# A change to a kernel

A Trainium2 kernel in raw Bass. Each change is traced through the code before it is run; then its result is given, and at the end why.

## The inputs

From the reference program:

~~~python
D_MODEL = 1024
BATCH = 1
SEQ = 512
DEPTH = 2
N_MIXERS = 2
N_HEADS = 8
QK_NOPE_DIM = 128
QK_ROPE_DIM = 64
V_HEAD_DIM = 128
Q_LORA_RANK = 512
KV_LORA_RANK = 256
ROPE_THETA = 10000.0
Q_BLOCK = 128
POOL_WINDOWS = (2, 4, 8, 16)
N_POOL_GROUPS = len(POOL_WINDOWS)
POOL_GROUP_DIM = D_MODEL // N_POOL_GROUPS
D_FF_DENSE = 2688
N_EXPERTS = 8
TOP_K = 2
D_FF_EXPERT = 1344
MOE_BLOCK = 256
RMS_EPS = 1e-6
N_MLA_LAYERS = (DEPTH + 1) // 2
N_POOL_LAYERS = DEPTH // 2
kernel_name = "hybrid_mla_pool_moe_decoder"
_drawn_inputs = setup_inputs
def setup_inputs(seed: int = 0) -> dict:
    key = jax.random.key(seed)
    ks = iter(jax.random.split(key, 32))
    def w(shape, fan_in):
        return jax.random.normal(next(ks), shape, jnp.float32) * (fan_in ** -0.5)
    def gain(shape):
        return 1.0 + 0.05 * jax.random.normal(next(ks), shape, jnp.float32)
    LA, LB = N_MLA_LAYERS, N_POOL_LAYERS
    x = jax.random.normal(next(ks), (BATCH, SEQ, D_MODEL), jnp.float32)
    positions = (jnp.arange(SEQ, dtype=jnp.int32)[None, :]
                 + jax.random.randint(next(ks), (BATCH, 1), 0, 1024, dtype=jnp.int32))
    return {
        "x": x,
        "positions": positions,
        "attn_norm": gain((DEPTH, D_MODEL)),
        "ffn_norm": gain((DEPTH, D_MODEL)),
        "mla_w_down": w((LA, D_MODEL, Q_LORA_RANK + KV_LORA_RANK + QK_ROPE_DIM), D_MODEL),
        "mla_q_norm": gain((LA, Q_LORA_RANK)),
        "mla_w_uq": w((LA, Q_LORA_RANK, N_HEADS * (QK_NOPE_DIM + QK_ROPE_DIM)), Q_LORA_RANK),
        "mla_kv_norm": gain((LA, KV_LORA_RANK)),
        "mla_w_ukv": w((LA, KV_LORA_RANK, N_HEADS * (QK_NOPE_DIM + V_HEAD_DIM)), KV_LORA_RANK),
        "mla_w_o": w((LA, N_HEADS * V_HEAD_DIM, D_MODEL), N_HEADS * V_HEAD_DIM),
        "pool_w": w((LB, N_POOL_GROUPS, POOL_GROUP_DIM, POOL_GROUP_DIM), POOL_GROUP_DIM),
        "pool_scale": gain((LB, D_MODEL)),
        "ffn_w_gate": w((LA, D_MODEL, D_FF_DENSE), D_MODEL),
        "ffn_w_up": w((LA, D_MODEL, D_FF_DENSE), D_MODEL),
        "ffn_w_down": w((LA, D_FF_DENSE, D_MODEL), D_FF_DENSE),
        "moe_router": w((LB, D_MODEL, N_EXPERTS), D_MODEL),
        "moe_w_gate": w((LB, N_EXPERTS, D_MODEL, D_FF_EXPERT), D_MODEL),
        "moe_w_up": w((LB, N_EXPERTS, D_MODEL, D_FF_EXPERT), D_MODEL),
        "moe_w_down": w((LB, N_EXPERTS, D_FF_EXPERT, D_MODEL), D_FF_EXPERT),
        "final_norm": gain((D_MODEL,)),
    }
def setup_inputs(seed=0):
    import zlib
    import numpy as np
    out = dict(_drawn_inputs(seed))
    spreads = {}
    factors = {'mla_q_norm': 2.741}
    for name, (base, spread) in spreads.items():
        noise = np.random.default_rng([zlib.crc32(name.encode()), seed]).standard_normal(out[name].shape)
        drawn = base * np.exp(spread * noise) if base else spread * noise
        out[name] = __import__('jax').numpy.asarray(drawn.astype(out[name].dtype))
    for name, factor in factors.items():
        out[name] = (out[name] * factor).astype(out[name].dtype)
    return out
~~~

## The kernel

This version passes the check below. Parts that the changes do not touch are left out, as marked.

~~~python
from contextlib import ExitStack
import concourse.bass as bass
import numpy as np
from concourse import mybir
F32 = mybir.dt.float32
F32R = mybir.dt.float32r
BF16 = mybir.dt.bfloat16
I32 = mybir.dt.int32
ACT = mybir.ActivationFunctionType
ALU = mybir.AluOpType
AX = mybir.AxisListType
P = 128
D = 1024
S = 512
T = S // P
KD = D // P
H = 8
NOPE = 128
ROPE = 64
# ... lines 20 to 23 left out
FF = 2688
FT = FF // P
FG = 3
FI = FT // FG
E = 8
FE = 1344
FEF = FE // P
FTAIL = FE - FEF * P
WINDOWS = (2, 4, 8, 16)
WMAX = max(WINDOWS)
GD = D // len(WINDOWS)
EPS = 1e-6
# ... lines 36 to 47 stand in the diff
UNIT = 1024
SLOTS = 8
STAGES = 8
STAGES_OWN = 6
class plan_weights:
    def __init__(self):
        self.at = {}
        flat = []
        def add(name, slots, stages, twice=()):
            for j, (slot, stage) in enumerate(zip(slots, stages)):
                flat.append(((name, j), slot, stage, 2 if j in twice else 1))
        add("down", range(8), (0, 1, 2, 3, 4, 5, 0, 1))
        for _ in range(H // 2):
            add("pair", (0, 1, 2), (2, 3, 4))
        add("wo", (3, 4, 5, 6, 7, 0, 1, 2), (5, 0, 1, 2, 3, 4, 5, 0))
# ... lines 63 to 73 stand in the diff
            back = n - last[stage] if stage in last else None
            last[stage] = n
            seen.setdefault(place, []).append((n, uses[stage], back, slot, stage))
        for place, times in seen.items():
            inner = 4 if place[0] == "step" else 1
            backs = [b for _, _, b, _, _ in times if b is not None]
            n0, u0, _, slot, stage = times[0]
            dn, du = (times[1][0] - n0, times[1][1] - u0) if len(times) > 1 else (0, 0)
            jn, ju = (times[inner][0] - n0, times[inner][1] - u0) if len(times) > inner else (0, 0)
            if place[0] == "tail":
                dn = du = 0
            self.at[place] = (n0, u0, dn, du, jn, ju, min(backs) if backs else None, slot, stage)
    def unit(self, name, j, i=0, job=0):
        n0, _, dn, _, jn, _, _, _, _ = self.at[name, j]
        return i * dn + job * jn + n0
    def landed(self, name, j, i=0, job=0):
        _, u0, _, du, _, ju, _, _, _ = self.at[name, j]
        return (i * du + job * ju + u0) * 16
    def back(self, name, j):
        return self.at[name, j][6]
    def slot(self, name, j):
        return self.at[name, j][7]
    def stage(self, name, j):
        return self.at[name, j][8]
def trunk(nc, a, out):
    plan = plan_weights()
    with ExitStack() as ctx:
        def sb(name, shape, dt=F32):
            return ctx.enter_context(nc.sbuf_tensor(name, shape, dt))
        def sem(name):
            return ctx.enter_context(nc.semaphore(name))
        bank = [ctx.enter_context(nc.psum_tensor(f"bank{b}", [P, 512], F32)) for b in range(8)]
        w_hi = sb("w_hi", [P, SLOTS, UNIT], F32R)
        w_lo = sb("w_lo", [P, SLOTS, UNIT], F32R)
        stage_own = sb("stage_own", [P, STAGES_OWN, UNIT])
        big_hi = sb("big_hi", [P, 8 * S], F32R)
        big_lo = sb("big_lo", [P, 8 * S], F32R)
        act_hi_mem = sb("act_hi_mem", [P, 6 * S], F32R)
        act_lo_mem = sb("act_lo_mem", [P, 6 * S], F32R)
        h = sb("h", [P, T, D])
        scratch = sb("scratch", [P, 9216])
        cos_t = sb("cos_t", [P, T, ROPE])
        sin_t = sb("sin_t", [P, T, ROPE])
        ident = sb("ident", [P, P])
        ident_b = sb("ident_b", [P, P], BF16)
        causal = sb("causal", [P, P], BF16)
        ones_b = sb("ones_b", [P, P], BF16)
        before_b = sb("before_b", [P, P], BF16)
        zeros = sb("zeros", [P, P])
# ... lines 123 to 128 stand in the diff
        rms = sb("rms", [P, 24])
        neg_max = sb("neg_max", [P, 8])
        row_sum = sb("row_sum", [P, 8])
        row_inv = sb("row_inv", [P, 8])
        picked = sb("picked", [P, T, E], BF16)
        gate0 = sb("gate0", [P, T])
        gate1 = sb("gate1", [P, T])
        dest = sb("dest", [P, 2 * T], I32)
        table = sb("table", [1, 32], I32)
        posi = sb("posi", [P, T], I32)
        iota_e = sb("iota_e", [P, E])
# ... lines 140 to 150 stand in the diff
        xn = view(0, T * D, T)
        junk = view(4096, 1024)
        cn = view(5120, 1792, 2)
        krope_tmp = view(6912, 128, 2)
        gain_c = view(7040, QR + KVR)
        freq = view(5120, ROPE // 2)
        posf = view(5152, T)
        angle, turns, folded, over = (view(5184 + P * n, P, T) for n in range(4))
        trig_arg = view(7808, 384).rearrange("p (a t n) -> p a t n", a=3, t=T)
        gain = view(8192, D)
        qn = view(0, 1024, 2)
        kn = view(1024, 1024, 2)
        v_nat = view(2048, 1024, T)
        qrT = view(3072, 512)
        qr_nat = view(3584, 512)
        rope_tmp = view(4096, 1024, 2)
        probs = view(5120, 2560, 2)
        probsT = view(7680, 1280)
        f_silu = view(4096, 1024, 2)
        f_act = view(5120, 1024, 2)
        xnT = view(5120, 1024, 8)
        pscale = view(6144, 1024)
        ptmp = view(7168, 512)
        route = view(7168, 1024)
        stage_more = view(0, 2048, 2)
# ... lines 176 to 183 stand in the diff
        fjunk = view(6144, 1024)
        def stage(s):
            return stage_own[:, s, :] if s < STAGES_OWN else stage_more[:, s - STAGES_OWN, :]
        xbuf = nc.dram_tensor("xbuf", (XROWS, D), F32, kind="Internal").ap()
        ybuf = nc.dram_tensor("ybuf", (JMAX * C, D), F32, kind="Internal").ap()
        landed = [sem(f"landed{s}") for s in range(STAGES)]
        x_landed = [sem(f"x_landed{t}") for t in range(T)]
        gain_landed = sem("gain_landed")
# ... lines 192 to 208 left out
        weight_lo = sem("weight_lo")
# ... lines 210 to 213 left out
        xn_ready = sem("xn_ready")
# ... lines 215 to 244 left out
        gu_done = sem("gu_done")
        silu_ready = sem("silu_ready")
        prod_ready = sem("prod_ready")
        act_hi = sem("act_hi")
        act_lo = sem("act_lo")
# ... lines 250 to 256 left out
        logits_done = sem("logits_done")
        chosen = sem("chosen")
        exp_gate = sem("exp_gate")
# ... lines 260 to 268 stand in the diff
        h_final = sem("h_final")
        out_ready = sem("out_ready")
        block = ctx.enter_context(nc.Block())
        gains = {"attn0": a["attn_norm"][0:1], "ffn0": a["ffn_norm"][0:1], "attn1": a["attn_norm"][1:2],
                 "ffn1": a["ffn_norm"][1:2], "final": a["final_norm"].rearrange("(o d) -> o d", o=1)}
# ... lines 274 to 278 left out
        m_gate, m_up = (a[n][0].rearrange("e (k p) n -> e p k n", p=P) for n in ("moe_w_gate", "moe_w_up"))
        m_down = a["moe_w_down"][0]
        @block.sync
# ... lines 282 to 288 stand in the diff
                    sp.dma_start(dst, src).then_inc(landed[s], 16)
            def cols(st, k, n):
                return st[:, 0:k * n].rearrange("p (k n) -> p k n", k=k)
            def x_in(t):
                sp.dma_start(h[:, t, :], a["x"][0, t * P:(t + 1) * P, :]).then_inc(x_landed[t], 16)
            def rows(name, k):
                load(name, k, lambda st: [(st[:, 0:rows_of[name].shape[1]], rows_of[name][k * P:(k + 1) * P, :])])
# ... lines 296 to 305 left out
            with sp.Fori(0, H // 2) as pair:
# ... lines 307 to 324 left out
            sp.wait_ge(routed, 1)
            sp.wait_ge(scattered, 16 * 2 * T)
            jobs = sp.value_load(table[0:1, 0:1], min_val=E, max_val=JMAX)
            with sp.Fori(0, jobs) as job:
                e = sp.value_load(table[0:1, bass.ds(job + 1, 1)], min_val=0, max_val=E - 1)
                e_next = sp.value_load(table[0:1, bass.ds(job + 2, 1)], min_val=0, max_val=E - 1)
                def columns(w, ee, off):
                    return w[bass.ds(ee, 1), :, :, bass.ds(off, P)].rearrange("o p k n -> p (o k) n")
                def down_rows(off, n=P):
                    return m_down[bass.ds(e, 1), bass.ds(off, n), :].rearrange("o p n -> p (o n)")
                with sp.Fori(0, (FEF - 2) // 2) as i:
                    for s in range(2):
                        off = i * (2 * P) + s * P
                        load("step", 3 * s, lambda st: [(st, down_rows(off))], i, job)
                        load("step", 3 * s + 1, lambda st: [(cols(st, 8, P), columns(m_gate, e, off + 2 * P))], i, job)
                        load("step", 3 * s + 2, lambda st: [(cols(st, 8, P), columns(m_up, e, off + 2 * P))], i, job)
                load("tail", 0, lambda st: [(st, down_rows((FEF - 2) * P))], 0, job)
                load("tail", 1, lambda st: [(cols(st, 8, P)[:, :, q * FTAIL:(q + 1) * FTAIL],
                                             expert_cols(w, e, FEF, FTAIL)) for q, w in enumerate((m_gate, m_up))], 0, job)
                load("tail", 2, lambda st: [(st, down_rows((FEF - 1) * P))], 0, job)
                load("tail", 3, lambda st: [(st[0:FTAIL, :], down_rows(FEF * P, FTAIL))], 0, job)
                for j, (w, f) in enumerate(((m_gate, 0), (m_up, 0), (m_gate, 1), (m_up, 1))):
                    load("tail", 4 + j, lambda st: [(cols(st, 8, P), expert_cols(w, e_next, f))], 0, job)
            for done in out_stored:
                sp.wait_ge(done, 16 * T // 2)
        @block.gpsimd
        def _(pool):
            steps = [0]
            def link(ins):
# ... lines 354 to 357 left out
            pool.dma_start(gain, gains["attn0"].partition_broadcast(P).rearrange("p o d -> p (o d)")).then_inc(gain_landed, 16)
            pool.dma_start(posi[:, :], a["positions"].rearrange("o (t p) -> p (o t)", p=P),
                           allow_slow_non_contiguous=True).then_inc(pos_landed, 16)
            pool.dma_start(freq, a["rope_freq"].partition_broadcast(P).rearrange("p o d -> p (o d)")
                           ).then_inc(freq_landed, 16)
            pool.dma_start(gain_c[:, 0:QR], a["mla_q_norm"].partition_broadcast(P).rearrange("p o d -> p (o d)")
                           ).then_inc(gainc_landed, 16)
            pool.dma_start(gain_c[:, QR:], a["mla_kv_norm"].partition_broadcast(P).rearrange("p o d -> p (o d)")
# ... lines 366 to 396 left out
            for n, w in enumerate(WINDOWS):
# ... lines 398 to 400 left out
                    link(g.affine_select(out=m[:, n, :], in_=m[:, n, :], compare_op=ALU.is_ge, fill=0.0, base=w - 1,
                                         pattern=[[-1, width]], channel_multiplier=1))
                link(g.tensor_tensor(band[:, n, 0:P], band[:, n, 0:P], ident[:, :], ALU.subtract))
# ... lines 404 to 410 stand in the diff
                               ).then_inc(zero_stored, 16)
            pool.wait_ge(pv_done, H)
            pool.wait_ge(pT_dve, H)
            pool.wait_ge(xn_ready, T)
            pool.dma_start(gain, gains["ffn0"].partition_broadcast(P).rearrange("p o d -> p (o d)")).then_inc(gain_landed, 16)
            pool.wait_ge(xn_ready, 2 * T)
            pool.dma_start(gain, gains["attn1"].partition_broadcast(P).rearrange("p o d -> p (o d)")).then_inc(gain_landed, 16)
            pool.dma_start(pscale, a["pool_scale"].partition_broadcast(P).rearrange("p o d -> p (o d)")
# ... lines 419 to 426 stand in the diff
                pool.indirect_dma_start(out=xbuf, out_offset=bass.IndirectOffsetOnAxis(ap=dest[:, c:c + 1], axis=0),
                                        in_=xn[:, c % T, :], in_offset=None).then_inc(scattered, 16)
            pool.wait_ge(scattered, 16 * 2 * T)
            pool.sem_inc(yn_free, 1)
            pool.dma_start(xg, xbuf[0:C, :].rearrange("(k p) n -> p k n", p=CH)).then_inc(xg_landed, 16)
            jobs = pool.value_load(table[0:1, 0:1], min_val=E, max_val=JMAX)
            with pool.Fori(0, jobs) as job:
                pool.wait_ge(xT_done, job + 1)
                pool.dma_start(xg, xbuf[bass.ds(job * C + C, C), :].rearrange("(k p) n -> p k n", p=CH)
                               ).then_inc(xg_landed, 16)
                pool.wait_ge(y_ready, job + 2)
                pool.dma_start(ybuf[bass.ds(job * C, C), :].rearrange("(k p) n -> p k n", p=CH), yn
# ... lines 439 to 446 stand in the diff
                for k in range(2):
                    pool.indirect_dma_start(out=y_in[:, 2 * (t % 2) + k, :], out_offset=None, in_=ybuf,
                                            in_offset=bass.IndirectOffsetOnAxis(ap=dest[:, k * T + t:k * T + t + 1], axis=0)
                                            ).then_inc(y_gathered[t % 2], 16)
        @block.scalar
        def _(act):
# ... lines 453 to 458 left out
            def split(name, j, i=0, job=0, n=UNIT, parts=P):
                st, sl = plan.stage(name, j), plan.slot(name, j)
                act.wait_ge(landed[st], plan.landed(name, j, i, job))
                s.copy(w_hi[0:parts, sl, 0:n], stage(st)[0:parts, 0:n]).then_inc(weight_hi, 1)
# ... lines 463 to 475 left out
            def c_std_of(t):
                if t < T - 1:
                    act.wait_ge(c_done, t + 1)
                else:
                    act.wait_ge(down_freed, KD)
# ... lines 481 to 486 left out
            def c_hi(t):
# ... lines 488 to 490 left out
                s.copy(ckvT_hi[:, :, tok], bank[3][:, 0:2 * P].rearrange("p (k n) -> p k n", k=2)).then_inc(cT_hi, 1)
# ... lines 492 to 513 left out
            def attention(pair, following):
# ... lines 515 to 520 left out
                def exps(hd):
                    for qb in range(T):
                        n = (qb + 1) * P
                        at = qb * (qb + 1) // 2 * P
                        col = 4 * hd + qb
                        act.wait_ge(max_ready, pair * 8 + col + 1)
                        s.activation(probs[:, hd, at:at + n], bank[col][:, 0:n], ACT.Exp, bias=neg_max[:, col:col + 1],
                                     accum_out=row_sum[:, col:col + 1]).then_inc(exp_ready, 1)
                def turned(hd):
# ... lines 530 to 533 left out
                    s.copy(probsT[:, 896:1280], bank[4 * hd + 2][:, 0:384]).then_inc(pT_act, 1)
                def head_out(hd):
                    act.wait_ge(pv_done, pair * 2 + hd + 1)
                    s.copy(oT_hi[:, bass.ds(pair * 2 + hd, 1), :], bank[4 * hd + 3][:, :].unsqueeze(1)).then_inc(o_hi, 1)
# ... lines 538 to 558 left out
            def ffn_act(i, j):
                act.wait_ge(gu_done, i * FG + j + 1)
                s.activation(f_silu[:, j % 2, :], bank[2 * (j % 2)][:, :], ACT.Silu).then_inc(silu_ready, 1)
                act.wait_ge(prod_ready, i * FG + j + 1)
                s.copy(f_hi[:, j, :], f_act[:, j % 2, :]).then_inc(act_hi, 1)
            def ffn(i, following):
                ffn_act(i, 0)
                for j in range(4, 9):
                    split("ffn", j, i)
# ... lines 568 to 570 left out
            with act.Fori(0, FI - 1) as i:
                ffn(i, lambda: [split("ffn", j, i + 1) for j in range(4)])
            ffn(FI - 1, lambda: [split("pool", j) for j in range(2)])
            for t in range(T):
                act.wait_ge(h_ffn, 8 * (FI - 1) + 4 + t + 1)
                norm_std(2 * T + t, t)
# ... lines 577 to 584 stand in the diff
            for t in range(T):
                act.wait_ge(h_mix, t + 1)
                norm_std(3 * T + t, t)
                if t:
                    rows_T(t - 1)
# ... lines 590 to 637 stand in the diff
                s.activation(rms[:, t:t + 1], sumsq[:, t:t + 1], ACT.Sqrt, bias=eps_t[:, 0:1]).then_inc(std_ready, 1)
                act.wait_ge(out_ready, t + 1)
                act.dma_start(out[0, t * P:(t + 1) * P, :], final[:, t % 2, :]).then_inc(out_stored[t % 2], 16)
# ... lines 641 to 643 left out
        def _(pe):
            t_ = nc.tensor
            def mm3(dst, st_hi, st_lo, mv_hi, mv_lo, start, stop, check=False):
                t_.matmul(dst, st_lo, mv_hi, start=start, stop=False, skip_group_check=check)
                t_.matmul(dst, st_hi, mv_lo, start=False, stop=False, skip_group_check=check)
                return t_.matmul(dst, st_hi, mv_hi, start=False, stop=stop, skip_group_check=check)
            def weights(name, j, i=0, job=0):
                pe.wait_ge(weight_lo, plan.unit(name, j, i, job) + 1)
                return plan.slot(name, j)
            def transposes(src, banks):
                for k in range(8):
                    last = t_.transpose(bank[banks[k // 4]][:, k % 4 * P:k % 4 * P + P], src[:, k * P:(k + 1) * P], ident[:, :])
                return last
            def norm_T(q, t):
                pe.wait_ge(xn_ready, q + 1)
# ... lines 659 to 664 left out
            def down(t):
# ... lines 666 to 669 left out
                def part(k, half):
                    lo, hi = ((0, QR), (QR, DOWN))[half]
                    sl = weights("down", k)
# ... lines 673 to 700 left out
            def attention(pair):
                sl = [weights("pair", j, pair) for j in range(3)]
# ... lines 703 to 744 left out
                def scores(hd):
# ... lines 746 to 748 left out
                    for qb in range(T):
                        dst, n = bank[4 * hd + qb], (qb + 1) * P
# ... lines 751 to 754 left out
                def turn(hd):
                    for qb in range(T):
                        pe.wait_ge(probs_ready, pair * 8 + 4 * hd + qb + 1)
                        at = qb * (qb + 1) // 2 * P
                        for kb in range(qb + 1):
                            col = (qb - kb) * P + (256 if kb == 3 else 0)
# ... lines 761 to 781 left out
            def project(t):
# ... lines 783 to 785 left out
                def part(k, half):
                    sl = weights("wo", k)
# ... lines 788 to 803 left out
            with pe.Fori(0, FI) as i:
                for j in range(FG):
                    if j == 2:
                        pe.wait_ge(prod_ready, i * FG + 1)
                    for q in range(2):
                        sl = weights("ffn", 2 * j + q, i)
# ... lines 810 to 812 left out
                    last.then_inc(gu_done, 1)
                sl = [weights("ffn", 2 * FG + j, i) for j in range(FG)]
                pe.wait_ge(act_lo, i * FG + 2)
                for half in range(2):
                    at = slice(512 * half, 512 * half + 512)
                    for j in range(FG):
                        if j == 2 and half == 0:
                            pe.wait_ge(act_lo, i * FG + 3)
# ... lines 821 to 828 left out
            pe.wait_ge(xn_ready, 3 * T)
            for d in range(KD):
# ... lines 831 to 833 left out
                dst = bank[d % 4]
# ... lines 835 to 837 left out
                for t in range(1, T):
                    n = P + WMAX if t < T - 1 else P
                    last = t_.matmul(dst[:, t * P:t * P + n], chunk[t], band[:, g, 0:n], start=False, stop=t == T - 1,
                                     skip_group_check=True)
                last.then_inc(z_done, 1)
            def mix(t):
                if t >= 2:
                    pe.wait_ge(h_mix, t - 1)
                for g in range(4):
                    sl = weights("pool", g // 2)
# ... lines 848 to 853 left out
            def logits(t):
                norm_T_at = 2 * T + t
                pe.wait_ge(xn_ready, 3 * T + t + 1)
# ... lines 857 to 866 left out
            pe.wait_ge(z_lo, KD)
# ... lines 868 to 873 left out
            for t in range(T):
                for c in range(t + 1):
                    last = t_.matmul(bank[3][:, t * E:(t + 1) * E], (before_b if c == t else ones_b)[:, :], picked[:, c, :],
                                     start=c == 0, stop=c == t)
            for c in range(T):
                last = t_.matmul(bank[3][:, T * E:(T + 1) * E], ones_b[:, :], picked[:, c, :], start=c == 0, stop=c == T - 1)
            last.then_inc(rank_done, 1)
            def x_T(at):
                pe.wait_ge(xg_landed, at * 16)
                for k in range(KD):
                    b, k0 = ((1, 0), (7, 3), (3, 6))[k // 3]
                    for q in range(2):
# ... lines 886 to 950 stand in the diff
                    for k in range(KD):
                        last = t_.transpose(bank[4 + 2 * q + k // 4][0:CH, k % 4 * P:k % 4 * P + P], yT[:, k, q * CH:(q + 1) * CH],
# ... lines 953 to 955 left out
        def _(dve):
# ... lines 957 to 962 left out
            def split(name, j, i=0, job=0, n=UNIT, parts=P):
                st, sl = plan.stage(name, j), plan.slot(name, j)
                dve.wait_ge(weight_hi, plan.unit(name, j, i, job) + 1)
                v.tensor_tensor(w_lo[0:parts, sl, 0:n], stage(st)[0:parts, 0:n], w_hi[0:parts, sl, 0:n],
                                ALU.subtract).then_inc(weight_lo, 1)
# ... lines 968 to 984 left out
            def norm_rows(q, t):
                dve.wait_ge(std_ready, q + 1)
                col = q if q < 4 * T else q - 4 * T
                link(v.reciprocal(rms[:, col:col + 1], rms[:, col:col + 1]))
                dve.wait_ge(gain_landed, 16 * (q // T + 1))
                v.scalar_tensor_tensor(xn[:, t, :], h[:, t, :], rms[:, col:col + 1], gain, ALU.mult, ALU.mult
                                       ).then_inc(xn_ready, 1)
# ... lines 992 to 998 left out
            def rotate(out_, tmp, q, heads, t):
                n = len(range(*t.indices(T)))
                shape = [P, n, heads, ROPE]
                half = [P, n, heads, ROPE // 2]
# ... lines 1003 to 1020 left out
            def latents_lo(t):
# ... lines 1022 to 1026 left out
                v.tensor_tensor(ckvT_lo[:, :, tok], bank[3][:, 0:2 * P].rearrange("p (k n) -> p k n", k=2),
                                ckvT_hi[:, :, tok], ALU.subtract).then_inc(cT_lo, 1)
# ... lines 1029 to 1050 left out
            dve.sem_inc(o_lo, 2)
            def attention(pair, following, first):
# ... lines 1053 to 1071 left out
                v.tensor_tensor(qr_nat, qr_nat, rope_tmp[:, 0, :], ALU.add).then_inc(proj_dve, 1)
                dve.wait_ge(proj_done, pair * 7 + 6)
                v.tensor_copy(kn[:, 1, :], bank[6][:, :]).then_inc(proj_dve, 1)
                def softmax(hd):
                    def largest(qb):
                        col = 4 * hd + qb
                        dve.wait_ge(scores_done, pair * 8 + col + 1)
                        v.tensor_reduce(neg_max[:, col:col + 1], bank[col][:, 0:(qb + 1) * P], AX.X, ALU.max, negate=True
                                        ).then_inc(max_ready, 1)
                    def divide(qb):
                        col = 4 * hd + qb
                        at, n = qb * (qb + 1) // 2 * P, (qb + 1) * P
                        dve.wait_ge(exp_ready, pair * 8 + col + 1)
                        v.reciprocal(row_inv[:, col:col + 1], row_sum[:, col:col + 1]).then_inc(inv_ready, 1)
                        dve.wait_ge(inv_ready, pair * 8 + col + 1)
                        v.tensor_scalar(probs[:, hd, at:at + n], probs[:, hd, at:at + n], row_inv[:, col:col + 1], None,
                                        ALU.mult).then_inc(probs_ready, 1)
# ... lines 1089 to 1099 left out
                def head_out(hd):
                    dve.wait_ge(o_hi, pair * 2 + hd + 1)
                    at = bass.ds(pair * 2 + hd, 1)
                    v.tensor_tensor(oT_lo[:, at, :], bank[4 * hd + 3][:, :].unsqueeze(1), oT_hi[:, at, :],
                                    ALU.subtract).then_inc(o_lo, 1)
# ... lines 1105 to 1133 left out
            def ffn_act(i, j):
                n = i * FG + j + 1
                dve.wait_ge(silu_ready, n)
                v.tensor_tensor(f_act[:, j % 2, :], f_silu[:, j % 2, :], bank[2 * (j % 2) + 1][:, :], ALU.mult
                                ).then_inc(prod_ready, 1)
                dve.wait_ge(act_hi, n)
                v.tensor_tensor(f_lo[:, j, :], f_act[:, j % 2, :], f_hi[:, j, :], ALU.subtract).then_inc(act_lo, 1)
            def ffn(i, following):
# ... lines 1142 to 1146 left out
                for half in range(2):
                    following(half)
                    at = slice(512 * half, 512 * half + 512)
                    for t in range(T):
                        dve.wait_ge(ffn_done, i * 8 + 4 * half + t + 1)
                        v.tensor_tensor(h[:, t, at], bank[4 + t][:, :], h[:, t, at], ALU.add).then_inc(h_ffn, 1)
# ... lines 1153 to 1157 left out
            for d in range(KD):
                dve.wait_ge(z_hi, d + 1)
                v.tensor_tensor(zT_lo[:, d, :], bank[d % 4][:, :], zT_hi[:, d, :], ALU.subtract).then_inc(z_lo, 1)
# ... lines 1161 to 1163 left out
            def add_mix(t):
                dve.wait_ge(mix_done, t + 1)
                for half in range(2):
                    at = slice(512 * half, 512 * half + 512)
                    link(v.tensor_tensor(ptmp, bank[4 + 2 * (t % 2) + half][:, :], pscale[:, at], ALU.mult))
                    last = v.tensor_tensor(h[:, t, at], h[:, t, at], ptmp, ALU.add)
                    if half == 0:
                        link(last)
                last.then_inc(h_mix, 1)
            dve.wait_ge(pscale_landed, 16)
# ... lines 1174 to 1180 stand in the diff
            def tab(n, width=T * E):
                return route[:, n * 32:n * 32 + width]
            def by_expert(n):
# ... lines 1184 to 1188 left out
            logit, eq, first, second, spare = (by_expert(n) for n in range(5))
            best = [tab(5 + n, T) for n in range(4)]
            index, ends, starts, tmp8, count = (tab(9 + n, E) for n in range(5))
# ... lines 1192 to 1209 left out
            v.tensor_tensor(picked[:, :, :], first, second, ALU.add).then_inc(chosen, 1)
# ... lines 1211 to 1217 left out
            for more in range(2, -(-S // C)):
                link(v.scalar_tensor_tensor(starts, count, float(more * C), starts, ALU.is_gt, ALU.add))
            link(v.tensor_copy(ends, starts))
            for shift in (1, 2, 4):
                link(v.tensor_copy(tmp8, ends))
                link(v.tensor_tensor(ends[:, shift:], tmp8[:, shift:], tmp8[:, 0:E - shift], ALU.add))
            link(v.tensor_tensor(starts, ends, starts, ALU.subtract))
            link(v.tensor_scalar(starts, starts, float(C), None, ALU.mult))
            link(v.tensor_tensor(spare, bank[3][:, 0:T * E].rearrange("p (t e) -> p t e", t=T), per_expert(starts), ALU.add))
            for n, onehot in enumerate((first, second)):
                link(v.tensor_tensor(eq, onehot, spare, ALU.mult))
                link(v.tensor_reduce(place_f[:, n * T:(n + 1) * T], eq, AX.X, ALU.add))
            link(v.tensor_copy(dest[:, :], place_f))
            link(v.tensor_copy(job_end, ends[0:1, :].unsqueeze(1).broadcast_to([1, 16, E])))
            link(v.tensor_copy(job_no, iota_j[0:1, :].unsqueeze(2).broadcast_to([1, 16, E])))
            link(v.tensor_tensor(job_end, job_end, job_no, ALU.is_le))
            link(v.tensor_reduce(job_exp, job_end, AX.X, ALU.add))
# ... lines 1235 to 1267 stand in the diff
                                            ALU.mult, ALU.add))
                v.scalar_tensor_tensor(h[:, t, :], y_in[:, 2 * (t % 2) + 1, :], gate1[:, t:t + 1], h[:, t, :],
                                       ALU.mult, ALU.add).then_inc(h_final, 1)
                dve.wait_ge(std_ready, 4 * T + t + 1)
                link(v.reciprocal(rms[:, t:t + 1], rms[:, t:t + 1]))
                dve.wait_ge(gain_landed, 16 * 5)
                if t >= 2:
                    dve.wait_ge(out_stored[t % 2], 16 * (t // 2))
                v.scalar_tensor_tensor(final[:, t % 2, :], h[:, t, :], rms[:, t:t + 1], gain, ALU.mult, ALU.mult
# ... lines 1277 to 1292 left out
~~~

## The check

Each version is built for the chip and then run in the instruction-level simulator with its race detector on. The run must end, and the outputs must be finite and agree with the reference within bounds. A version can fail by a data race, a semaphore race, a deadlock, NaN or inf, wrong values, a read of memory that it has not written, or a refusal by the build. The simulator fills memory that was never written with NaN and refuses most reads of bytes that still belong to an earlier tile.

## Change 1, to the kernel above

~~~diff
--- before.py
+++ after.py
@@ -36,12 +36,14 @@
 SCALE = (NOPE + ROPE) ** -0.5
 NEG = -1e30
 THETA = 10000.0
-C = 160
+C = 144
 CH = C // 2
 JMAX = E + 2 * S // (C + 1)
 XROWS = (JMAX + 1) * C
-ZP = 120
+ZP = CH
 MACTS = FEF + 1
+AHEAD = 8
+JUNITS = 3 * FEF + 2
 ROUND = 1.5 * 2.0 ** 23
 TWO_PI = (6.28125, 0.00193500518798828125, 2 * np.pi - 6.28125 - 0.00193500518798828125)
 PI_IN = 3.1415925
@@ -63,11 +65,12 @@
         for _ in range(FI):
             add("ffn", (0, 1, 2, 3, 0, 1, 4, 5, 6), (0, 1, 2, 3, 4, 5, 0, 1, 2))
         add("pool", (7, 2), (3, 4))
-        add("pre", (0, 1, 3, 4), (5, 0, 1, 2))
+        self.split = len(flat)
+        add("pre", (None,) * 4, (2, 3, 4, 5))
         for _ in range(3):
             for _ in range((FEF - 2) // 2):
-                add("step", (2, 0, 1, 5, 3, 4), range(6))
-            add("tail", (2, 6, 5, 7, 0, 1, 3, 4), range(8), twice=(1,))
+                add("step", (None,) * 6, range(6))
+            add("tail", (None,) * 8, (0, 1, 6, 7, 2, 3, 4, 5), twice=(1,))
         last, uses, seen = {}, [0] * STAGES, {}
         for n, (place, slot, stage, dmas) in enumerate(flat):
             uses[stage] += dmas
@@ -123,6 +126,7 @@
         band = sb("band", [P, 4, P + WMAX])
         band0 = sb("band0", [P, 4, WMAX])
         krT = sb("krT", [P, S])
+        e_act = sb("e_act", [P, 2, C])
         router = sb("router", [P, KD, E])
         eps_t = sb("eps_t", [P, 1])
         sumsq = sb("sumsq", [P, 24])
@@ -140,11 +144,9 @@
         iota_j = sb("iota_j", [1, 16])
         hnT_hi, hnT_lo = (m[:, :].rearrange("p (k s) -> p k s", k=8) for m in (big_hi, big_lo))
         oT_hi, oT_lo, zT_hi, zT_lo = hnT_hi, hnT_lo, hnT_hi, hnT_lo
-        xT_hi, xT_lo = (m[:, 0:KD * C].rearrange("p (k s) -> p k s", k=KD) for m in (big_hi, big_lo))
         cqT_hi, cqT_lo = (m[:, 0:4 * S].rearrange("p (k s) -> p k s", k=4) for m in (act_hi_mem, act_lo_mem))
         ckvT_hi, ckvT_lo = (m[:, 4 * S:6 * S].rearrange("p (k s) -> p k s", k=2) for m in (act_hi_mem, act_lo_mem))
         f_hi, f_lo = (m[:, 0:FG * S].rearrange("p (k s) -> p k s", k=FG) for m in (act_hi_mem, act_lo_mem))
-        e_hi, e_lo = (m[:, 0:2 * C].rearrange("p (k s) -> p k s", k=2) for m in (act_hi_mem, act_lo_mem))
         def view(at, n, k=None):
             v = scratch[:, at:at + n]
             return v if k is None else v.rearrange("p (k n) -> p k n", k=k)
@@ -176,8 +178,8 @@
         yn = scratch[0:CH, 2048:4096].rearrange("p (k n) -> p k n", k=2)
         xg = scratch[0:CH, 4096:6144].rearrange("p (k n) -> p k n", k=2)
         yT = view(6144, KD * C, KD)
-        e_silu = view(7424, 2 * C, 2)
-        e_act = view(7424 + 2 * C, 2 * C, 2)
+        xT = view(6144 + KD * C, KD * C, KD)
+        e_silu = krT[:, 0:2 * C].rearrange("p (k n) -> p k n", k=2)
         e_up = e_silu[:, 1, :]
         y_in = view(0, 4096, 4)
         final = view(4096, 2048, 2)
@@ -260,9 +262,8 @@
         rank_done = sem("rank_done")
         routed = sem("routed")
         xT_done = sem("xT_done")
-        xT_hi_ready = sem("xT_hi_ready")
-        xT_lo_ready = sem("xT_lo_ready")
-        y_done = sem("y_done")
+        xT_ready = sem("xT_ready")
+        expert_used = sem("expert_used")
         yT_ready = sem("yT_ready")
         y_nat_done = sem("y_nat_done")
         y_ready = sem("y_ready")
@@ -282,7 +283,11 @@
         def _(sp):
             def load(name, j, pieces, i=0, job=0):
                 back = plan.back(name, j)
-                if back is not None:
+                if name in ("step", "tail"):
+                    sp.wait_ge(expert_used, plan.unit(name, j, i, job) - (back - 1) + (AHEAD - plan.split))
+                elif name == "pre":
+                    sp.wait_ge(weight_lo, plan.split)
+                elif back is not None:
                     sp.wait_ge(weight_lo, plan.unit(name, j, i, job) - (back - 1))
                 s = plan.stage(name, j)
                 for dst, src in pieces(stage(s)):
@@ -404,7 +409,7 @@
                 link(g.tensor_tensor(band0[:, n, :], band0[:, n, :], ident[:, 0:WMAX], ALU.subtract))
             pool.sem_inc(consts_ready, 1)
             pool.wait_ge(down_freed, KD)
-            half = XROWS // 2
+            half = (JMAX + 1) // 2 * C
             for rows in (xbuf[0:half, :], xbuf[half:, :], ybuf[E * C:, :]):
                 pool.dma_start(rows.rearrange("(p r) (c n) -> p (r c) n", p=ZP, n=P),
                                zeros[0:ZP, :].unsqueeze(1).broadcast_to([ZP, rows.shape[0] // ZP * (D // P), P])
@@ -419,8 +424,6 @@
                            ).then_inc(pscale_landed, 16)
             pool.wait_ge(xn_ready, 3 * T)
             pool.dma_start(gain, gains["ffn1"].partition_broadcast(P).rearrange("p o d -> p (o d)")).then_inc(gain_landed, 16)
-            pool.wait_ge(xn_ready, 4 * T)
-            pool.dma_start(gain, gains["final"].partition_broadcast(P).rearrange("p o d -> p (o d)")).then_inc(gain_landed, 16)
             pool.wait_ge(routed, 1)
             pool.wait_ge(zero_stored, 48)
             for c in range(2 * T):
@@ -439,8 +442,7 @@
                                ).then_inc(y_stored, 16)
                 pool.wait_ge(y_stored, job * 16 + 16)
                 pool.sem_inc(yn_free, 1)
-            pool.wait_ge(weight_lo, jobs * plan.at["tail", 0][4] + plan.unit("step", 0))
-            pool.nop(nofuse=True)
+            pool.dma_start(gain, gains["final"].partition_broadcast(P).rearrange("p o d -> p (o d)")).then_inc(gain_landed, 16)
             for t in range(T):
                 if t >= 2:
                     pool.wait_ge(h_final, t - 1)
@@ -577,8 +579,6 @@
             for d in range(KD):
                 act.wait_ge(z_done, d + 1)
                 s.copy(zT_hi[:, d, :], bank[d % 4][:, :]).then_inc(z_hi, 1)
-            for j in range(4):
-                split("pre", j)
             def rows_T(t):
                 act.wait_ge(xnT_done, 2 * T + t + 1)
                 s.copy(xnT[:, 0:4, :], bank[0][:, :].rearrange("p (k n) -> p k n", k=4)).then_inc(xnT_hi, 1)
@@ -590,48 +590,32 @@
             rows_T(T - 1)
             act.wait_ge(chosen, 1)
             s.activation(gate1[:, :], gate1[:, :], ACT.Exp).then_inc(exp_gate, 1)
-            def x_high(at):
-                act.wait_ge(xT_done, at)
-                for b, k0, k1 in ((1, 0, 3), (7, 3, 6), (3, 6, 8)):
-                    last = s.copy(xT_hi[:, k0:k1, :], bank[b][:, 0:(k1 - k0) * C].rearrange("p (k n) -> p k n", n=C))
-                last.then_inc(xT_hi_ready, 1)
             act.wait_ge(routed, 1)
-            x_high(1)
             act.sem_inc(y_ready, 1)
             jobs = act.value_load(table[0:1, 0:1], min_val=E, max_val=JMAX)
             with act.Fori(0, jobs) as job:
-                def step(f, par, before, after):
-                    act.wait_ge(gu_done, job * MACTS + f + (FT + 1))
+                used = job * JUNITS + AHEAD
+                def silu(par, count):
+                    act.wait_ge(expert_used, used + count)
                     s.activation(e_silu[:, par, :], bank[2 * par][:, 0:C], ACT.Silu).then_inc(silu_ready, 1)
-                    before()
-                    act.wait_ge(prod_ready, job * MACTS + f + (FT + 1))
-                    s.copy(e_hi[:, par, :], e_act[:, par, :]).then_inc(act_hi, 1)
-                    after()
+                silu(0, 2)
                 with act.Fori(0, (FEF - 2) // 2) as i:
-                    for q in range(2):
-                        step(i * 2 + q, q, lambda: split("step", 3 * q, i, job),
-                             lambda: [split("step", 3 * q + r, i, job) for r in (1, 2)])
-                step(FEF - 2, 0, lambda: split("tail", 0, 0, job), lambda: split("tail", 1, 0, job))
-                step(FEF - 1, 1, lambda: split("tail", 2, 0, job),
-                     lambda: [split("tail", 3, 0, job, parts=FTAIL), split("tail", 4, 0, job)])
-                act.wait_ge(gu_done, job * MACTS + (FT + MACTS))
+                    silu(1, i * 6 + 4)
+                    silu(0, i * 6 + 7)
+                silu(1, JUNITS - 4)
+                act.wait_ge(expert_used, used + (JUNITS - 2))
+                act.wait_ge(prod_ready, job * MACTS + (FT + MACTS - 1))
                 s.activation(e_silu[0:FTAIL, 0, :], bank[0][0:FTAIL, 0:C], ACT.Silu)
                 s.copy(e_up[0:FTAIL, :], bank[0][FTAIL:P, 0:C]).then_inc(silu_ready, 1)
-                x_high(job + 2)
-                act.wait_ge(prod_ready, job * MACTS + (FT + MACTS))
-                s.copy(e_hi[0:FTAIL, 0, :], e_act[0:FTAIL, 0, :]).then_inc(act_hi, 1)
-                split("tail", 5, 0, job)
-                act.wait_ge(y_done, job + 1)
+                act.wait_ge(expert_used, used + JUNITS)
                 for b, k0, k1 in ((4, 0, 3), (5, 3, 6), (6, 6, 8)):
                     last = s.copy(yT[:, k0:k1, :], bank[b][:, 0:(k1 - k0) * C].rearrange("p (k n) -> p k n", n=C))
                 last.then_inc(yT_ready, 1)
-                split("tail", 6, 0, job)
                 act.wait_ge(y_nat_done, job + 1)
                 act.wait_ge(yn_free, job + 1)
                 for b in range(4):
                     last = s.copy(yn[:, b // 2, (b % 2) * 512:(b % 2) * 512 + 512], bank[4 + b][0:CH, :])
                 last.then_inc(y_ready, 1)
-                split("tail", 7, 0, job)
             for t in range(T):
                 act.wait_ge(h_final, t + 1)
                 link(s.activation(fjunk, h[:, t, :], ACT.Square, scale=D ** -0.5, accum_out=sumsq[:, t:t + 1]))
@@ -886,65 +870,56 @@
                         col = (k - k0) * C + q * CH
                         last = t_.transpose(bank[b][:, col:col + CH], xg[:, q, k * P:(k + 1) * P], ident[0:CH, 0:CH])
                 last.then_inc(xT_done, 1)
+            def landed_unit(name, j, i=0, job=0):
+                st = plan.stage(name, j)
+                pe.wait_ge(landed[st], plan.landed(name, j, i, job))
+                return stage(st)
+            def columns(dst, w):
+                for k in range(KD):
+                    last = t_.matmul(dst[:, 0:C], w[:, k * P:(k + 1) * P], xT[:, k, :], start=k == 0, stop=k == KD - 1)
+                return last.then_inc(expert_used, 1)
             def gate_up(name, j, par, i=0, job=0):
                 for q in range(2):
-                    sl = weights(name, j + q, i, job)
-                    for k in range(KD):
-                        last = mm3(bank[2 * par + q][:, 0:C], w_hi[:, sl, k * P:(k + 1) * P], w_lo[:, sl, k * P:(k + 1) * P],
-                                   xT_hi[:, k, :], xT_lo[:, k, :], k == 0, k == KD - 1)
-                last.then_inc(gu_done, 1)
-            def down_tile(name, j, par, f_done, i=0, job=0, first=False, final=False):
-                pe.wait_ge(act_lo, f_done)
-                sl = weights(name, j, i, job)
+                    columns(bank[2 * par + q], landed_unit(name, j + q, i, job))
+            def down_tile(name, j, par, prod, i=0, job=0, first=False, final=False):
+                pe.wait_ge(prod_ready, prod)
+                w = landed_unit(name, j, i, job)
                 n = FTAIL if final else P
                 for k in range(KD):
                     col = k % 3 * C
-                    last = mm3(bank[4 + k // 3][:, col:col + C], w_hi[0:n, sl, k * P:(k + 1) * P], w_lo[0:n, sl, k * P:(k + 1) * P],
-                               e_hi[0:n, par, :], e_lo[0:n, par, :], first and k % 3 == 0, final, check=True)
-                return last
+                    last = t_.matmul(bank[4 + k // 3][:, col:col + C], w[0:n, k * P:(k + 1) * P], e_act[0:n, par, :],
+                                     start=first and k % 3 == 0, stop=final, skip_group_check=True)
+                last.then_inc(expert_used, 1)
             pe.wait_ge(routed, 1)
+            pe.sem_inc(expert_used, AHEAD)
             x_T(1)
-            pe.wait_ge(xT_hi_ready, 1)
-            pe.wait_ge(xT_lo_ready, 1)
+            pe.wait_ge(xT_ready, 1)
             gate_up("pre", 0, 0)
             jobs = pe.value_load(table[0:1, 0:1], min_val=E, max_val=JMAX)
             with pe.Fori(0, jobs) as job:
                 acts = job * MACTS + FT
-                pe.wait_ge(weight_lo, job * plan.at["tail", 0][4] + plan.unit("step", 0))
+                turns = (FEF - 2) // 2 - 1
                 for q in range(2):
-                    sl = plan.slot("pre", 2 + q)
-                    for k in range(KD):
-                        last = mm3(bank[2 + q][:, 0:C], w_hi[:, sl, k * P:(k + 1) * P], w_lo[:, sl, k * P:(k + 1) * P],
-                                   xT_hi[:, k, :], xT_lo[:, k, :], k == 0, k == KD - 1)
-                last.then_inc(gu_done, 1)
+                    st = plan.stage("pre", 2 + q)
+                    pe.wait_ge(landed[st], job * (16 * plan.at["tail", 6 + q][5]) + plan.landed("pre", 2 + q))
+                    columns(bank[2 + q], stage(st))
                 pe.wait_ge(y_ready, job + 1)
                 down_tile("step", 0, 0, acts + 1, 0, job, first=True)
-                pe.wait_ge(prod_ready, acts + 1)
                 gate_up("step", 1, 0, 0, job)
-                for_rest = (FEF - 2) // 2 - 1
-                with pe.Fori(0, for_rest) as i:
+                with pe.Fori(0, turns) as i:
                     down_tile("step", 3, 1, acts + i * 2 + 2, i, job)
-                    pe.wait_ge(prod_ready, acts + i * 2 + 2)
                     gate_up("step", 4, 1, i, job)
                     down_tile("step", 0, 0, acts + i * 2 + 3, i + 1, job)
-                    pe.wait_ge(prod_ready, acts + i * 2 + 3)
                     gate_up("step", 1, 0, i + 1, job)
-                down_tile("step", 3, 1, acts + (2 * for_rest + 2), for_rest, job)
-                pe.wait_ge(prod_ready, acts + (2 * for_rest + 2))
-                gate_up("step", 4, 1, for_rest, job)
+                down_tile("step", 3, 1, acts + (2 * turns + 2), turns, job)
+                gate_up("step", 4, 1, turns, job)
                 down_tile("tail", 0, 0, acts + FEF - 1, 0, job)
-                pe.wait_ge(prod_ready, acts + FEF - 1)
-                sl = weights("tail", 1, 0, job)
-                for k in range(KD):
-                    last = mm3(bank[0][:, 0:C], w_hi[:, sl, k * P:(k + 1) * P], w_lo[:, sl, k * P:(k + 1) * P],
-                               xT_hi[:, k, :], xT_lo[:, k, :], k == 0, k == KD - 1)
-                last.then_inc(gu_done, 1)
+                columns(bank[0], landed_unit("tail", 1, 0, job))
                 pe.wait_ge(prod_ready, acts + FEF)
                 x_T(job + 2)
                 down_tile("tail", 2, 1, acts + FEF, 0, job)
-                down_tile("tail", 3, 0, acts + MACTS, 0, job, final=True).then_inc(y_done, 1)
-                pe.wait_ge(xT_hi_ready, job + 2)
-                pe.wait_ge(xT_lo_ready, job + 2)
+                down_tile("tail", 3, 0, acts + MACTS, 0, job, final=True)
+                pe.wait_ge(xT_ready, job + 2)
                 gate_up("tail", 4, 0, 0, job)
                 pe.wait_ge(yT_ready, job + 1)
                 for q in range(2):
@@ -1174,7 +1149,6 @@
             for t in range(T):
                 add_mix(t)
                 norm_rows(3 * T + t, t)
-                split("pre", t)
                 if t:
                     rows_T(t - 1)
             rows_T(T - 1)
@@ -1235,33 +1209,26 @@
             link(v.tensor_scalar(job_exp, job_exp, float(E - 1), None, ALU.min))
             link(v.tensor_copy(table[0:1, 0:1], ends[0:1, E - 1:E]))
             v.tensor_copy(table[0:1, 1:17], job_exp).then_inc(routed, 1)
-            def x_low(at):
-                dve.wait_ge(xT_hi_ready, at)
+            def x_out(at):
+                dve.wait_ge(xT_done, at)
                 for b, k0, k1 in ((1, 0, 3), (7, 3, 6), (3, 6, 8)):
-                    last = v.tensor_tensor(xT_lo[:, k0:k1, :], bank[b][:, 0:(k1 - k0) * C].rearrange("p (k n) -> p k n", n=C),
-                                           xT_hi[:, k0:k1, :], ALU.subtract)
-                last.then_inc(xT_lo_ready, 1)
-            x_low(1)
+                    last = v.tensor_copy(xT[:, k0:k1, :], bank[b][:, 0:(k1 - k0) * C].rearrange("p (k n) -> p k n", n=C))
+                last.then_inc(xT_ready, 1)
+            x_out(1)
             dve.wait_ge(routed, 1)
             jobs = dve.value_load(table[0:1, 0:1], min_val=E, max_val=JMAX)
             with dve.Fori(0, jobs) as job:
-                def step(f, par, before, after, n=P):
-                    up = bank[2 * par + 1][:, 0:C] if n == P else e_up[0:n, :]
+                def product(f, par):
                     dve.wait_ge(silu_ready, job * MACTS + f + (FT + 1))
-                    v.tensor_tensor(e_act[0:n, par, :], e_silu[0:n, par, :], up, ALU.mult).then_inc(prod_ready, 1)
-                    before()
-                    dve.wait_ge(act_hi, job * MACTS + f + (FT + 1))
-                    v.tensor_tensor(e_lo[0:n, par, :], e_act[0:n, par, :], e_hi[0:n, par, :], ALU.subtract
-                                    ).then_inc(act_lo, 1)
-                    after()
-                with dve.Fori(0, (FEF - 2) // 2) as i:
+                    v.tensor_tensor(e_act[:, par, :], e_silu[:, par, :], bank[2 * par + 1][:, 0:C], ALU.mult
+                                    ).then_inc(prod_ready, 1)
+                with dve.Fori(0, FEF // 2) as i:
                     for q in range(2):
-                        step(i * 2 + q, q, lambda: split("step", 3 * q, i, job),
-                             lambda: [split("step", 3 * q + r, i, job) for r in (1, 2)])
-                step(FEF - 2, 0, lambda: split("tail", 0, 0, job), lambda: split("tail", 1, 0, job))
-                step(FEF - 1, 1, lambda: split("tail", 2, 0, job),
-                     lambda: [split("tail", 3, 0, job, parts=FTAIL), split("tail", 4, 0, job)])
-                step(FEF, 0, lambda: x_low(job + 2), lambda: [split("tail", j, 0, job) for j in (5, 6, 7)], n=FTAIL)
+                        product(i * 2 + q, q)
+                dve.wait_ge(silu_ready, job * MACTS + (FT + MACTS))
+                v.tensor_tensor(e_act[0:FTAIL, 0, :], e_silu[0:FTAIL, 0, :], e_up[0:FTAIL, :], ALU.mult
+                                ).then_inc(prod_ready, 1)
+                x_out(job + 2)
             for t in range(T):
                 dve.wait_ge(y_gathered[t % 2], 32 * (t // 2 + 1))
                 link(v.scalar_tensor_tensor(h[:, t, :], y_in[:, 2 * (t % 2), :], gate0[:, t:t + 1], h[:, t, :],
~~~

### Trace

1. The diff, hunk by hunk.
- Constants: C 144, CH 72, ZP 72, AHEAD 8, JUNITS 32; JMAX becomes 8 + 1024//145 = 15, XROWS 2304.
- Plan: `self.split`; new stages for "pre" and "tail"; no slots for "pre", "step" and "tail".
- SBUF: `e_act` becomes a tensor; `xT` moves to scratch 7296..8448; `e_silu` moves into `krT`.
- Semaphores: `xT_ready` and `expert_used` replace four.
- SP: `load` waits on `expert_used` or `weight_lo`.
- Pool: zero fill split; the final gain load moves behind the jobs; one `weight_lo` wait goes.
- ACT, PE, DVE: the expert runs on plain F32 from the stages; hi/lo copies and expert splits go.

2. Sizes. Extra jobs cost 145 choices for an expert's first and 144 for each further one. Seven cost at most 1015, and eight need at least 145 + 7·144 = 1153 > 1024, so 15 jobs suffice. `table[1:17]` covers job + 2 ≤ 16. The xg prefetch ends at row 16·144 = 2304 = XROWS. The zero fills cover 1152, 1152 and 7·144 = 1008 rows; over 72 partitions that is 16, 16 and 14. `range(2, -(-S // C))` is 2, 3 as before. Three blocks of 144 take 432 of a bank's 512 words. All fit.

3. Space in bytes per partition. w_hi+w_lo 65536, stage_own 24576, big 32768, act 24576, h 16384, scratch 36864: 200704. cos+sin 2048, ident 512, four bf16 squares 1024, zeros 512, band 2304, band0 256, krT 2048, e_act 1152: 210560. The small ones, rounded to 32, add about 992: 211552. The Trainium skill's SBUF page leaves about 208 KiB, 212992. About 1440 remain.

4. Does PE consume units in plan order? Relative to `split`, pre is 0..3, steps 4..27, tail 28..35. PE runs pre 0,1; pre 2,3; step 0; step 1,2; then 3; 4,5; 0; 1,2 three times; then 3; 4,5; tail 0, 1, 2, 3; tail 4,5. The next job opens with stages of pre 2,3, which tail 6,7 refilled. That is 2+24+4+2 = 32 per job, in order.

5. SP waits. Consuming relative unit m brings `expert_used` to 8 + m + 1. The load of n waits for n − back + 1 + 8, exactly the count of its predecessor. Minimum backs: steps 6, tail 0,1 6, tail 2,3 32, tail 4..7 8. First step 0: 4−5+8 = 7, step 1: 8, step 2: 9 (pre 0 consumed). First tail 2: 30−31+8 = 7, tail 3: 8. `pe.sem_inc(expert_used, AHEAD)` covers the 7s and 8s. In the next job, step 0 waits for unit n−6, the previous tail 2, which needs no later load. No cycle. Stage 0 and 1 were last read by splits, and the earlier pre load waited `weight_lo` ≥ split on the same queue.

6. Landing counts. Stage 4 gets pre 2 once, then four steps and tail 6: `ju` is 5, so job·80 + the pre count is tail 6's landing. Tail 1 counts two DMAs and PE waits for both. The next load of a stage follows its consumption, so increments of two units do not mix.

7. ACT counts. silu(0,2): pre 0,1. i=0: 4 is pre 2,3; 7 is step 0,1,2. i=1: 10, 13. i=3: 22, 25. Then 28 is all steps; 30 is tail 0 and 1; 32 is tail 2 and 3. This gives 1+8+1+1 = 11 `silu_ready`, equal to MACTS. DVE runs 5·2 products plus the tail, also 11.

8. Can `e_silu` or `e_act` be overwritten early? The f=2 gate_up follows `down_tile("step", 0, ...)`, which waits product 0, so ACT's 7 implies product 0 and the down read of e_act[0]. The same holds for par 1. The tail writes `e_up` = e_silu[:,1] after `prod_ready` FT+10 in job 0, so product 9 is done; its e_act[0] write follows count 30, beyond tail 0 at 29. The next job's gate_up follows tail 3, which waits the eleventh product. The Trainium skill's TensorE page states that matmuls complete in order, so these counts carry the earlier reads.

9. PSUM. x_T writes 1, 7, 3 after product 9; 1 and 3 were read by products 8 and 9, and 7 by ACT before `y_ready` job+1. The tail's bank 0 write follows tail 0, which waits for product 8. Tail 4's banks 0,1 wait for the last product and `xT_ready`; bank 3 in the next job also follows `xT_ready`. Banks 4..6 are read at count 32, rewritten after `yT_ready`, and reused after `y_ready`. In the accumulation only k = 0, 3, 6 of the first tile start a bank, and other columns overwrite with clear bits. That matches the PSUM rule for disjoint columns.

10. `xT` ends at 8448 but `gain` starts at 8192: is it overwritten live? x_out(1) follows `xT_done`, hence `routed`, after DVE's last norm read of the ffn1 gain and last use of `route`. The final gain is now loaded after the last `y_stored`. The last xT reader is gate_up tail 4, before `y_nat_done` on PE, then `y_ready`, then pool. x_out(job+2) waits for x_T, which is behind tail 1's matmul, so it does not overwrite a pending read. DVE still waits 16·5, and five gain loads exist. Closed.

11. The removed pool wait. y_in 0..2048 shares `stage_more`; tail 2,3 of the last job are consumed before `y_nat_done`, so `y_ready` covers them. yn is free by `y_stored`. fjunk over yT follows `y_nat_done`; final over xg follows the last x_T.

12. Deadlock round a job. x_T(job+2) needs xg, issued after `xT_done` job+1. Tail 3 needs the eleventh product, which needs count 30 and the tenth product only. ACT's yT needs 32, already given. It closes.

13. Operands. stage, xT and e_act are all F32 at partition 0; the tail uses 64 rows of both. The printed band matmul already uses F32. ACT's bank[0][FTAIL:P] move is unchanged. krT's 288 of 512 columns are written before they are read; its attention readers are long past. Tail 6,7 of the last job land unread in stage_own; nothing reads or rewrites them. The pre loads' own call lines are left out.

14. No fault is established. The riskiest access is `xT` over `gain`, closed by the gain load behind `pool.wait_ge(y_stored, job * 16 + 16)`. Precision rises with F32, so values should hold. Residual risk is the narrow space and the left-out lines. The forecast is a pass.

Verdict before the run: it passes the check (chance of passing: 84 in 100).

### Result

The version failed with a semaphore race.

~~~text
SemaphoreRace: The program ends on core 0 but no engine of the core is ordered after these semaphore increments. Wait for each on core 0 before the program ends (a plain Pool drain also waits for Pool's own DMAs):
  semaphore $104 landed4: SP (I-361) (incremented it to 880)
  semaphore $105 landed5: SP (I-365) (incremented it to 816)
~~~

## Trying a fix

The message says that nothing is ordered after the last increments of `landed4` and `landed5`, at 880 and 816, both issued by SP. They are tail 6 and tail 7. Before the job loop the two counts stand at 240 and 176 (the "pre" loads). Each job adds five loads, 80, so both totals mean eight jobs. PE waits for these loads only as the next job opens, at `job * (16 * plan.at["tail", 6 + q][5])`; the last job has no successor. The change removed `split("tail", 7, 0, job)` and its tail 6 twin, whose ACT waits covered them. One wait per semaphore for the final count would repair it. SP, the issuer, holds `jobs` and has a printed end. Tail 0 to 5 are awaited by PE within their own job.

~~~diff
--- before.py
+++ after.py
@@ -351,4 +351,7 @@
                 for j, (w, f) in enumerate(((m_gate, 0), (m_up, 0), (m_gate, 1), (m_up, 1))):
                     load("tail", 4 + j, lambda st: [(cols(st, 8, P), expert_cols(w, e_next, f))], 0, job)
+            for q in range(2):
+                last_stage = plan.stage("pre", 2 + q)
+                sp.wait_ge(landed[last_stage], jobs * (16 * plan.at["tail", 6 + q][5]) + plan.landed("pre", 2 + q))
             for done in out_stored:
                 sp.wait_ge(done, 16 * T // 2)
~~~

With eight jobs the waits ask for 8·80 + 240 = 880 and 8·80 + 176 = 816, the very totals in the message, so they cover every increment and cannot wait for one that never comes. SP has no later load to delay, and no memory is added. An expression over `jobs` after the loop was already used on Pool. What remains is a second fault, such as wrong values, that this report hid. A pass is likely. Chance of passing: 90 in 100.

The patched version passed the check.

The run confirms that waiting for both final counts on SP removes the report and that no second fault lay behind it in this check; the patched version was not run on a chip. It cures the fault: the end now follows both loads, and nothing of the change is given up. Pool after its job loop, which also holds `jobs`, would do too. In the text of the try, 240 and 176 are not the "pre" loads alone: those give 16 to each of the two stages, and the rest comes from the loads planned before them.

## Why change 1 failed

Before the program ends some engine of the core has to be ordered after a DMA's completion increment (a wait gives this, and a plain Pool drain also does for Pool's own DMAs), even when no instruction reads what it loaded. The rule comes from the message. Before the change, ACT's splits of tail 6 and 7 waited for their landings within the job, in the last trip too. Nothing reads the bytes again, so harm on a chip is unclear.

The trace in hindsight. Step 13 met the fault and closed it: "Tail 6,7 of the last job land unread in stage_own; nothing reads or rewrites them." It assumed that a load whose data is unused needs no wait. It asked about the bytes and never about the completion increment.

Step 6 had the needed count, since PE's wait in trip `job` covers the previous trip's tail 6 and 7. Asking which wait covers the last trip would have shown none. Step 1 listed the expert splits as removed, but no step listed the landing waits inside them; step 11 followed only the removed Pool wait.

Step 5 is also loose. The wait is not always "exactly the count of its predecessor", because `back` is a minimum. The next job's step 0 waits for unit 30, while its stage was last used by tail 0 at unit 28. That is stricter and harmless. Step 1 miscounts: the diff drops three semaphores, `xT_hi_ready`, `xT_lo_ready` and `y_done`, not four; this has no effect on the result. Step 14's forecast falls with step 13; in this check the patched version bore out its finding on the values.

To carry over. When a change removes per-load waits or moves a prefetch's wait into the next loop trip, check which engine waits for the last trip's DMA increments before the program ends, even if their data is never read.
